# A change to a kernel

A Trainium2 kernel in raw Bass. Each change is traced through the code before it is run; then its result is given, and at the end why.

## The inputs

From the reference program:

~~~python
D_MODEL = 1024
BATCH = 1
SEQ = 512
DEPTH = 1
DEC_BATCH = 8
DEC_SEQ = 8
PAST_LEN = 4096
PAGE_SIZE = 128
D_MIX = D_MODEL
D_A = D_MIX // 2
D_B = D_MIX - D_A
GROUP_DIM = 64
N_GROUPS_A = D_A // GROUP_DIM
N_GROUPS_B = D_B // GROUP_DIM
CONV_A = 3
CONV_B = 31
IN_COLS = 3 * D_A + 2 * D_B
N_EXPERT_GROUPS = 4
EXPERTS_PER_GROUP = 8
N_EXPERTS = N_EXPERT_GROUPS * EXPERTS_PER_GROUP
TOP_K_FINE = 2
D_EXPERT = D_MODEL // 4
RMS_EPS = 1e-6
LN_EPS = 1e-5
kernel_name = "hymba_conv_hier_moe_step"
_drawn_inputs = setup_inputs
def setup_inputs(seed: int = 0) -> dict:
    key = jax.random.key(seed)
    ks = jax.random.split(key, 24)
    f32 = jnp.float32
    nrm = lambda k, shape, s: jax.random.normal(k, shape, f32) * s
    return {
        "x_prompt": nrm(ks[0], (BATCH, SEQ, D_MODEL), 1.0),
        "x_sample": nrm(ks[1], (DEC_BATCH, DEC_SEQ, D_MODEL), 1.0),
        "state_conv_a": nrm(ks[2], (DEPTH, DEC_BATCH, CONV_A - 1, D_A), 1.0),
        "state_conv_b": nrm(ks[3], (DEPTH, DEC_BATCH, CONV_B - 1, D_B), 1.0),
        "g_mix": 1.0 + nrm(ks[4], (DEPTH, D_MODEL), 0.02),
        "w_in": nrm(ks[5], (DEPTH, D_MODEL, IN_COLS), D_MODEL ** -0.5),
        "conv_a_w": nrm(ks[6], (DEPTH, CONV_A, D_A), CONV_A ** -0.5),
        "conv_b_w": nrm(ks[7], (DEPTH, CONV_B, D_B), CONV_B ** -0.5),
        "conv_b_bias": nrm(ks[8], (DEPTH, D_B), 0.02),
        "ln_g": 1.0 + nrm(ks[9], (DEPTH, D_B), 0.02),
        "ln_b": nrm(ks[10], (DEPTH, D_B), 0.02),
        "w_out": nrm(ks[11], (DEPTH, D_MIX, D_MODEL), D_MIX ** -0.5),
        "g_ffn": 1.0 + nrm(ks[12], (DEPTH, D_MODEL), 0.02),
        "w_coarse": nrm(ks[13], (DEPTH, D_MODEL, N_EXPERT_GROUPS), D_MODEL ** -0.5),
        "b_coarse": nrm(ks[14], (DEPTH, N_EXPERT_GROUPS), 0.01),
        "w_fine": nrm(ks[15], (DEPTH, N_EXPERT_GROUPS, D_MODEL, EXPERTS_PER_GROUP), D_MODEL ** -0.5),
        "b_fine": nrm(ks[16], (DEPTH, N_EXPERT_GROUPS, EXPERTS_PER_GROUP), 0.01),
        "w_gate": nrm(ks[17], (DEPTH, N_EXPERTS, D_MODEL, D_EXPERT), D_MODEL ** -0.5),
        "w_up": nrm(ks[18], (DEPTH, N_EXPERTS, D_MODEL, D_EXPERT), D_MODEL ** -0.5),
        "w_down": nrm(ks[19], (DEPTH, N_EXPERTS, D_EXPERT, D_MODEL), D_EXPERT ** -0.5),
        "g_final": 1.0 + nrm(ks[20], (D_MODEL,), 0.02),
    }
def setup_inputs(seed=0):
    import zlib
    import numpy as np
    out = dict(_drawn_inputs(seed))
    spreads = {}
    factors = {'conv_b_bias': 3.144,
     'ln_g': 8.981,
     'ln_b': 3.759,
     'b_coarse': 11.549,
     'b_fine': 13.663,
     'g_final': 25.722,
     'g_ffn': 3.09}
    for name, (base, spread) in spreads.items():
        noise = np.random.default_rng([zlib.crc32(name.encode()), seed]).standard_normal(out[name].shape)
        drawn = base * np.exp(spread * noise) if base else spread * noise
        out[name] = __import__('jax').numpy.asarray(drawn.astype(out[name].dtype))
    for name, factor in factors.items():
        out[name] = (out[name] * factor).astype(out[name].dtype)
    return out
~~~

## The kernel

This version passes the check below. Parts that the changes do not touch are left out, as marked.

~~~python
import concourse.bass as bass
from concourse import mybir
from contextlib import ExitStack
D = 1024
P = 128
KC = D // P
SEQ = 512
NS, SL = 8, 8
NTOK = SEQ + NS * SL
NT = (NTOK + P - 1) // P
TROWS = [min(P, NTOK - t * P) for t in range(NT)]
HALF = NTOK // 2
DA = 512
CC = DA // P
KA, KB = 3, 31
HA, HB = KA - 1, KB - 1
UA = HA + SEQ + NS * (HA + SL)
UB = HB + SEQ + NS * (HB + SL)
SA, SB = HA + SEQ, HB + SEQ
WA, WB = HA + SL, HB + SL
NG, EG = 4, 8
NE = NG * EG
F = 256
T = 64
NSLOT = 6
NPAIR = NE // 2
NBLK = NPAIR + NE + (2 * NTOK - NE * (T // 2 + 1)) // T
NIDX = NBLK + 4
PAD = 2048
QR = NS * HB // 2
XN_DVE = 4
RMS_EPS, LN_EPS = 1e-6, 1e-5
def build_step(nc, a, out):
    fp32, bf16 = mybir.dt.float32, mybir.dt.bfloat16
    i32, u32 = mybir.dt.int32, mybir.dt.uint32
    ALU = mybir.AluOpType
    ACT = mybir.ActivationFunctionType
    AX = mybir.AxisListType
    y_prompt, y_sample, na_p, nb_p, na_s, nb_s = out
    ctx = ExitStack()
    with ctx:
        def sb(name, shape, dt=fp32):
            return ctx.enter_context(nc.sbuf_tensor(name, shape, dt))
        def sem(name):
            return ctx.enter_context(nc.semaphore(name))
        h2_dram = nc.dram_tensor("h2_rows", (NTOK, D), fp32, kind="Internal").ap()
        y_dram = nc.dram_tensor("y_rows", (2 * NTOK, D), fp32, kind="Internal").ap()
        y_half = y_dram.rearrange("r (h d) -> (r h) d", h=2)
        PART = KC * F
        RX = sb("region_x", [P, NT * D])
        RH = sb("region_h", [P, NT * D])
        RW = sb("region_w", [P, 5 * KC * DA])
# ... lines 53 to 59 left out
        SEC = KC * DA
        sec = {n: RW[:, i * SEC:(i + 1) * SEC].rearrange("p (k n) -> p k n", k=KC)
               for i, n in enumerate(["vb", "gb", "c", "va", "b"])}
        w_out_sb = RW[:, 0:2 * SEC].rearrange("p (k n) -> p k n", k=KC)
        places = [(SLOT0, 0, SLOT0, 2 * PART),
                  (RW, 2 * SEC, RW, 2 * SEC + 2 * PART), (RW, 2 * SEC + 3 * PART, RW, 2 * SEC + 5 * PART),
                  (RW, 0, RW, 2 * PART), (z_t, 0, RW, 3 * PART),
                  (RX, D, ub_t, D)]
        slot_gu = [reg[:, lo:lo + 2 * PART] for reg, lo, _, _ in places]
        slot_dn = [reg[:, lo:lo + PART] for _, _, reg, lo in places]
        ub = ub_t[:, :].rearrange("p (c n) -> p c n", c=CC)
        ua = ua_t[:, :].rearrange("p (c n) -> p c n", c=CC)
# ... lines 72 to 91 left out
        yg = [[(SLOT0 if k == 0 else RW)[:, t * D:(t + 1) * D] for t in range(NT)] for k in range(2)]
        ident = sb("ident", [P, P])
        lnmean = sb("lnmean", [P, P])
        before = sb("before", [P, P], bf16)
        onesb = sb("onesb", [P, P], bf16)
        pst = sb("pst", [P, DA])
        prow = pst[0:KB + KA + 3, :]
        grow = sb("grow", [KC, P])
        par = sb("par", [P, CC * (KB + KA + 3)])
        gmix = sb("gmix", [P, KC])
        sa_rows = sb("sa_rows", [NS * HA, DA])
        sb_rows = sb("sb_rows", [P, 2 * DA])
        st_b = sb_rows
        xrow = sb_rows[0:T, :]
        st_p = pst
        hist_b = sb("hist_b", [P, CC * NS * HB])[:, :].rearrange("p (c n) -> p c n", c=CC)
        hist_a = sb("hist_a", [P, CC * NS * HA])[:, :].rearrange("p (c n) -> p c n", c=CC)
        wr = sb("wr", [P, KC * (NG + NE)])
        rbias = sb("rbias", [P, NG + NE])
        small = sb("small", [P, 64])
        lg = sb("lg", [P, NT * (NG + NE)])
        RTW = 900
# ... lines 114 to 122 left out
        PAIRS, ODD, LASTP = NE + 1, NE + 2, NE + 3
        eps_rms, eps_ln = small[:, 60:61], small[:, 61:62]
        carry = sb("carry", [P, 4])[:, :]
        NCON = 19 + 2 * CC
        NP = KB + KA + 3
        parv = par[:, :].rearrange("p (c n) -> p c n", c=CC)
        def wB(c, j):
            return parv[:, c, j:j + 1]
        def wA(c, j):
            return parv[:, c, KB + j:KB + j + 1]
        ps = [ctx.enter_context(nc.psum_tensor(f"bank{i}", [P, 512], fp32)) for i in range(8)]
# ... lines 134 to 136 left out
        s_rp = sem("s_rp")
        s_w = {n: sem(f"s_w_{n}") for n in ["vb", "gb", "c", "va", "b"]}
        s_w0 = sem("s_w0")
        s_wout = sem("s_wout")
        s_xr = sem("s_xr")
# ... lines 142 to 149 left out
        s_xT = sem("s_xT")
        s_hT = sem("s_hT")
        s_rstd1 = sem("s_rstd1")
        s_gT = sem("s_gT")
        s_pT = sem("s_pT")
        s_pe_par = sem("s_pe_par")
        s_chunk = sem("s_chunk")
# ... lines 157 to 170 left out
        s_zb = sem("s_zb")
        s_hist = sem("s_hist")
        s_histc = sem("s_histc")
        s_packb = sem("s_packb")
# ... lines 175 to 216 left out
        s_out = sem("s_out")
        at = [0]
        def col(n):
            at[0] += n
            return rt[:, at[0] - n:at[0]]
        iota32, iotaq, rplace = col(NE), col(NBLK), col(P + T)
        row_hi, row_lo = col(2 * NT), col(2 * NT)
# ... lines 224 to 229 left out
        eid2 = col(2 * NT).rearrange("p (t k) -> p t k", k=2)
        e4, fsel, oh4, pick, dlt = col(NG * NT), col(EG * NT), col(NG), col(NE), col(NT)
        mark = col(2)
        low32, sgn, sgnq, lower = col(2 * NT), col(2 * NT), col(2 * NT), col(2 * NT)
        rankf, rplf = col(2 * NT), col(2 * NT)
        blkf = col(2 * NT)
        assert at[0] <= RTW
        ati = [0]
        def coli(n):
            ati[0] += n
            return rti[:, ati[0] - n:ati[0]]
        ranki, rpl, qrel = coli(2 * NT), coli(2 * NT), coli(2 * NT)
        pari = rtu[:, 0:2 * NT]
        counti, nbi = coli(NE), coli(16 + NE)
        nblki, pairi, parti, rowi = coli(1), coli(1), coli(1), coli(2 * NT)
        PL = P + T
        ohr = ua_t[:, 0:2 * NT * PL].bitcast(bf16).rearrange("p (h i r) -> p h i r", h=2, i=2 * NT)
        ohe = ua_t[:, 2 * NT * PL:2 * NT * PL + 2 * NT * NE].rearrange("p (i e) -> p i e", e=NE)
        ohq = z_t[:, 2 * PART:2 * PART + NT * NBLK].bitcast(bf16).rearrange("p (i q) -> p i q", i=2 * NT)
        vrow, vtok, vge = [z_t[:, 2 * PART + (NT + i) * NBLK:2 * PART + (NT + i + 1) * NBLK] for i in range(3)]
        def two(v, t):
            return v[:, 2 * t:2 * t + 2]
        def ranks(t):
            bank = 6 + min(t, NT - 1) % 2
            return ps[bank][:, 64 + t * NE:64 + (t + 1) * NE]
        def place_rows(engine, t):
            for i in (2 * t, 2 * t + 1):
                for h, part in enumerate((row_hi, row_lo)):
                    ins = engine.tensor_scalar(ohr[:, h, i, :], rplace, rplf[:, i:i + 1], part[:, i:i + 1],
                                               ALU.is_equal, ALU.mult)
            return ins
        lgv = lg[:, :].rearrange("p (t n) -> p t n", t=NT)
        wrv = wr[:, :].rearrange("p (k n) -> p k n", k=KC)
        def sample(ap, start, width, lo, n):
            return ap[:, start:start + NS * width].rearrange("p (s w) -> p s w", s=NS)[:, :, lo:lo + n]
        block = ctx.enter_context(nc.Block())
        @block.sync
        def _(sp):
            xp, xs = a["x_prompt"][0], a["x_sample"].rearrange("s l d -> (s l) d")
            def rows_of(t):
                return xp[t * P:(t + 1) * P, :] if t < NT - 1 else xs[:, :]
            def load_x(t):
                sp.dma_start(x_in[0:TROWS[t], t, :], rows_of(t)).then_inc(s_x[t], 16)
            for t in range(NT):
                load_x(t)
            hb = a["state_conv_b"][0].rearrange("s j c -> (s j) c")
            for i in range(2):
                sp.dma_start(sb_rows[0:QR, i * DA:(i + 1) * DA], hb[i * QR:(i + 1) * QR, :]).then_inc(s_par, 16)
            cols = {"b": 0, "c": 1, "va": 2, "vb": 3, "gb": 4}
            w_in = a["w_in"][0].rearrange("(k p) n -> p k n", p=P)
            for lo, hi, done in ((0, KC // 2, s_w0), (KC // 2, KC, s_w["vb"])):
                sp.dma_start(sec["vb"][:, lo:hi, :], w_in[:, lo:hi, cols["vb"] * DA:(cols["vb"] + 1) * DA]).then_inc(done, 16)
            for n in ("gb", "c", "va", "b"):
                sp.dma_start(sec[n], w_in[:, :, cols[n] * DA:(cols[n] + 1) * DA]).then_inc(s_w[n], 16)
            parts = (a["w_gate"][0].rearrange("e (p k) f -> p e (k f)", k=KC),
                     a["w_up"][0].rearrange("e (p k) f -> p e (k f)", k=KC),
                     a["w_down"][0].rearrange("e (p c) d -> p e (c d)", c=F // P))
            def load_part(i, part, e):
                dst = slot_dn[i] if part == 2 else slot_gu[i][:, part * PART:(part + 1) * PART]
                sp.dma_start(dst, parts[part][:, bass.ds(e, 1), :].rearrange("p e n -> p (e n)"))\
                  .then_inc(s_wexp[i][part], 16)
            def load_expert(i, e):
                for part in range(3):
                    load_part(i, part, e)
            for part in range(2):
                load_part(0, part, 0)
            sp.dma_start(wrv[:, :, 0:NG], a["w_coarse"][0].rearrange("(k p) g -> p k g", p=P)).then_inc(s_rp, 16)
            for g in range(NG):
                sp.dma_start(wrv[:, :, NG + g * EG:NG + (g + 1) * EG],
                             a["w_fine"][0, g].rearrange("(k p) e -> p k e", p=P)).then_inc(s_rp, 16)
            sp.dma_start(rbias[:, 0:NG], a["b_coarse"].to_broadcast([P, NG])).then_inc(s_rp, 16)
            sp.dma_start(rbias[:, NG:NG + NE],
                         a["b_fine"].rearrange("l g e -> l (g e)").to_broadcast([P, NE])).then_inc(s_rp, 16)
            sp.wait_ge(s_chunk, 2 * CC)
            sp.dma_start(w_out_sb, a["w_out"][0].rearrange("(k p) n -> p k n", p=P)).then_inc(s_wout, 16)
            sp.wait_ge(s_chunk, 5 * CC)
            for t in range(NT):
                sp.dma_start(x1[0:TROWS[t], t, :], rows_of(t)).then_inc(s_xr, 16)
            sp.wait_ge(s_cb, 1)
            load_part(0, 2, 0)
            load_expert(1, 1)
            load_expert(2, 2)
            sp.wait_ge(s_za, CC)
            sp.wait_ge(s_zn, CC)
            load_part(5, 1, 5)
            load_part(5, 2, 5)
            sp.wait_ge(s_o, NT)
            load_expert(3, 3)
            sp.wait_ge(s_h2, NT)
            load_part(4, 0, 4)
            load_part(4, 1, 4)
            load_part(4, 2, 4)
            for i in range(2):
                sp.wait_ge(s_h2d[i], 16 * ((NT + 1 - i) // 2))
            sp.wait_ge(s_h2t, NT)
            sp.wait_ge(s_gath[0], 16)
            load_part(5, 0, 5)
            sp.wait_ge(s_tab, 1)
            def reload(it, i):
                last = sp.value_load(bound[0:1, bass.ds(it * NSLOT + (i + 1 - NSLOT), 1)],
                                     min_val=1, max_val=NBLK)
                for part in range(3):
                    if part == 0:
                        sp.wait_ge(s_gu, last)
                    if part == 2:
                        sp.wait_ge(s_down, last)
                    load_part(i, part, it * NSLOT + i)
# ... lines 337 to 348 left out
                      .then_inc(s_yg[k][t], 16)
            for t in range(NT):
                dst = y_prompt[0, t * P:(t + 1) * P, :] if t < NT - 1 else y_sample.rearrange("s l d -> (s l) d")
                sp.wait_ge(s_norm[t], 1)
                sp.dma_start(dst, x1[0:TROWS[t], t, :]).then_inc(s_out, 16)
            sp.wait_ge(s_hout, 16 * 5)
            sp.wait_ge(s_out, 16 * NT)
        @block.scalar
        def _(act):
            def rms(at, n, t, squared, done):
                act.wait_ge(squared, t + 1)
                nc.scalar.activation(small[0:n, at + 24 + t:at + 25 + t], small[0:n, at + t:at + t + 1], ACT.Sqrt,
                                     scale=1.0 / D, bias=eps_rms[0:n, :]).then_inc(done, 1)
            act.dma_start(grow[:, :], a["g_mix"][0].rearrange("(k p) -> k p", p=P)).then_inc(s_gmix, 16)
            r = 0
            for name, n in (("conv_b_w", KB), ("conv_a_w", KA)):
                act.dma_start(prow[r:r + n, :], a[name][0]).then_inc(s_par, 16)
                r += n
            for name in ("conv_b_bias", "ln_g", "ln_b"):
                act.dma_start(prow[r:r + 1, :], a[name]).then_inc(s_par, 16)
                r += 1
            act.dma_start(sa_rows[:, :], a["state_conv_a"][0].rearrange("s j c -> (s j) c")).then_inc(s_par, 16)
            act.wait_ge(s_eps, 1)
            nc.scalar.activation(small[:, 62:63], eps_rms, ACT.Sqrt)
            act.wait_ge(s_const, NCON)
            for t in range(NT):
                act.wait_ge(s_x[t], 16)
                if t:
                    act.wait_ge(s_sq1, t)
                n = TROWS[t]
                nc.scalar.activation(sqj[0:n, :], x_in[0:n, t, :], ACT.Square,
                                     accum_out=small[0:n, t:t + 1]).then_inc(s_sq1, 1)
                rms(0, n, t, s_sq1, s_rms1)
            for t in range(XN_DVE, NT):
                n = TROWS[t]
                act.wait_ge(s_rstd1, t - XN_DVE + 1)
                act.wait_ge(s_xT, t - 1)
                nc.scalar.activation(xn[0:n, t % 2, :], x_in[0:n, t, :], ACT.Copy, scale=small[0:n, 24 + t:25 + t])\
                  .then_inc(s_xn, 1)
            def evac(i, bank, dst, func):
                act.wait_ge(s_chunk, i + 1)
                for j in range(2):
                    ins = nc.scalar.activation(dst[:, j * HALF:(j + 1) * HALF], ps[2 * bank + j][:, 0:HALF], func)
                ins.then_inc(s_evac, 1)
            act.wait_ge(s_pT, 1)
            nc.scalar.activation(par[:, :], ps[1][:, 0:CC * NP], ACT.Copy)
            for c in range(CC):
                nc.scalar.activation(sample(ua[:, c, :], SA, WA, 0, HA),
                                     ps[1][:, 256 + c * NS * HA:256 + (c + 1) * NS * HA].rearrange("p (s j) -> p s j", s=NS),
                                     ACT.Copy)
                ins = nc.scalar.activation(sample(ub[:, c, :], SB, WB, 0, HB),
                                           ps[2 + c // 2][:, (c % 2) * NS * HB:(c % 2 + 1) * NS * HB]
                                           .rearrange("p (s j) -> p s j", s=NS), ACT.Copy)
            ins.then_inc(s_hist, 1)
            act.wait_ge(s_xn, NT)
            for c in range(CC):
                if c:
                    act.wait_ge(s_ub, c)
                evac(2 * c, 0, st[0], ACT.Copy)
                if c == 0:
                    nc.scalar.activation(small[:, 63:64], eps_rms, ACT.Sigmoid)
                evac(2 * c + 1, 1, st[1], ACT.Sigmoid)
            for c in range(CC):
                if c:
                    act.wait_ge(s_ua, c)
                evac(2 * CC + 3 * c, 0, st[2], ACT.Copy)
                if c == 3:
                    act.wait_ge(s_var, 1)
                    for j in range(2):
                        ins = nc.scalar.activation(rs[:, j * HALF:(j + 1) * HALF], ps[6 + j][:, 0:HALF], ACT.Sqrt, bias=eps_ln)
                    ins.then_inc(s_lnsd, 1)
                evac(2 * CC + 3 * c + 1, 1, st[3], ACT.Copy)
                if c == 1:
                    act.wait_ge(s_hist, 3)
                    nc.scalar.activation(st_p[0:HB, :], ps[6][0:HB, :], ACT.Copy)
                    nc.scalar.activation(st_b[0:QR, 0:DA], ps[7][0:QR, :], ACT.Copy).then_inc(s_histc, 1)
                if c == 3:
                    for k in range(CC):
                        act.wait_ge(s_zn, k + 1)
                        nc.scalar.activation(z[:, CC + k, :], z[:, CC + k, :], ACT.Silu,
                                             scale=parv[:, k, KB + KA + 1:KB + KA + 2],
                                             bias=parv[:, k, KB + KA + 2:KB + KA + 3]).then_inc(s_zb, 1)
                if c:
                    act.wait_ge(s_za, c)
                evac(2 * CC + 3 * c + 2, 2, st[4], ACT.Copy)
                if c == 1:
                    act.wait_ge(s_hist, 4)
                    nc.scalar.activation(st_b[0:QR, DA:2 * DA], ps[6][0:QR, :], ACT.Copy).then_inc(s_histc, 1)
                if c == 2:
                    for k in range(CC):
                        act.wait_ge(s_dev, k + 1)
                        nc.scalar.activation(sq[:, k, :], z[:, CC + k, :], ACT.Square).then_inc(s_sqb, 1)
            act.wait_ge(s_var, 1)
            act.dma_start(gffn, a["g_ffn"].to_broadcast([P, D])).then_inc(s_gf, 16)
            for t in range(NT):
# ... lines 444 to 456 left out
                for j in range(2):
                    ins = nc.scalar.activation(h2T[:, 4 * j:4 * j + 4, 0:n],
                                               ps[4 + j][:, 0:4 * n].rearrange("p (k n) -> p k n", k=4), ACT.Copy)
                ins.then_inc(s_h2T, 1)
            act.wait_ge(s_histc, 4)
            act.dma_start(gfin, a["g_final"].rearrange("(l d) -> l d", l=1).to_broadcast([P, D])).then_inc(s_gfin, 16)
            act.dma_start(nb_p[0, 0], st_p[0:HB, :]).then_inc(s_hout, 16)
            act.dma_start(na_s[0].rearrange("s j c -> (s j) c"), st_p[32:32 + NS * HA, :]).then_inc(s_hout, 16)
            act.dma_start(na_p[0, 0], st_p[64:64 + HA, :]).then_inc(s_hout, 16)
            nbs = nb_s[0].rearrange("s j c -> (s j) c")
            for i in range(2):
                act.dma_start(nbs[i * QR:(i + 1) * QR, :], st_b[0:QR, i * DA:(i + 1) * DA]).then_inc(s_hout, 16)
            act.wait_ge(s_mask, NT)
            nc.scalar.activation(e4, e4, ACT.Exp).then_inc(s_ex, 1)
# ... lines 471 to 474 left out
            def tokens_out(n):
                act.wait_ge(s_xt_ps, n)
                nc.scalar.activation(xT[:, :, :].rearrange("p k n -> p (k n)"), ps[0][:, :], ACT.Copy).then_inc(s_xt, 1)
            def block_of(q, b):
                act.wait_ge(s_gu, q * 2 + (b + 1))
                nc.scalar.activation(sg_m, ps[1][:, 0:P], ACT.Silu).then_inc(s_silu, 1)
                tokens_out(q * 2 + (b + 2))
                act.wait_ge(s_down, q * 2 + (b + 1))
                if not isinstance(q, int):
                    act.wait_ge(s_ysc[b], q * 16)
                nc.scalar.activation(yblk[b], ps[3][:, :], ACT.Copy).then_inc(s_yc, 1)
            tokens_out(1)
            for b in range(2):
# ... lines 488 to 494 left out
            for t in range(NT):
# ... lines 496 to 500 left out
                if t < NT - 1:
                    act.wait_ge(s_rstd3, t + 1)
                    nc.scalar.activation(x1[0:n, t, :], x1[0:n, t, :], ACT.Copy,
                                         scale=small[0:n, 40 + t:41 + t]).then_inc(s_scaled, 1)
        @block.gpsimd
        def _(pool):
            pool.memset(eps_rms, RMS_EPS).then_inc(s_eps, 1)
            pool.memset(ident[:, :], 0.0).then_inc(s_const0, 1)
            pool.memset(before[:, :], 1.0).then_inc(s_const0, 1)
            pool.memset(lnmean[:, :], 1.0 / DA).then_inc(s_const, 1)
            pool.memset(onesb[:, :], 1.0).then_inc(s_const, 1)
            for c in range(CC):
                pool.memset(ub[:, c, 0:HB], 0.0).then_inc(s_const, 1)
                pool.memset(ua[:, c, 0:HA], 0.0).then_inc(s_const, 1)
            pool.memset(lg[:, :], 0.0).then_inc(s_const, 1)
            pool.memset(m8, -3.0e38).then_inc(s_const, 1)
# ... lines 517 to 530 left out
            pool.wait_ge(s_const0, 2)
            pool.affine_select(out=ident[:, :], in_=ident[:, :], compare_op=ALU.not_equal, fill=1.0,
                               base=0, pattern=[[-1, P]], channel_multiplier=1).then_inc(s_const, 1)
            pool.affine_select(out=before[:, :], in_=before[:, :], compare_op=ALU.is_gt, fill=0.0,
                               base=0, pattern=[[1, P]], channel_multiplier=-1).then_inc(s_const, 1)
            pool.wait_ge(s_hist, 1)
            for c in range(CC):
                pool.wait_ge(s_evac, 2 * c + 2)
# ... lines 539 to 545 left out
                pool.tensor_copy(hist_b[:, c, :].rearrange("p (s j) -> p s j", s=NS),
                                 sample(ub[:, c, :], SB, WB, SL, HB)).then_inc(s_packb, 1)
            n3 = UA - HA
            for c in range(CC):
                pool.wait_ge(s_evac, 2 * CC + 3 * c + 2)
                pool.tensor_tensor(ua[:, c, HA:HA + SEQ], st[2][:, 0:SEQ], st[3][:, 0:SEQ], ALU.mult)
                pool.tensor_tensor(sample(ua[:, c, :], SA, WA, HA, SL),
                                   st[2][:, SEQ:NTOK].rearrange("p (s l) -> p s l", s=NS),
                                   st[3][:, SEQ:NTOK].rearrange("p (s l) -> p s l", s=NS), ALU.mult).then_inc(s_ua, 1)
                pool.wait_ge(s_ua, c + 1)
                pool.tensor_copy(hist_a[:, c, :].rearrange("p (s j) -> p s j", s=NS),
                                 sample(ua[:, c, :], SA, WA, SL, HA)).then_inc(s_packa, 1)
                base = 5 * c
                if c:
# ... lines 560 to 583 left out
            def fetch(b):
                pool.indirect_dma_start(stage[b], None, h2_dram[:, :],
                                        bass.IndirectOffsetOnAxis(ap=gcol[:, b:b + 1], axis=0),
                                        bounds_check=NTOK - 1, oob_is_err=False).then_inc(s_gath[b], 16)
# ... lines 588 to 593 left out
            def gather(g, b):
                pool.tensor_copy(gcol[:, b:b + 1], gidx[:, bass.ds(g, 1)]).then_inc(s_gi, 1)
                pool.wait_ge(s_gi, g + 1)
                pool.tensor_tensor(carry[:, 0:1], carry[:, 1:2], carry[:, 1:2], ALU.add)
                fetch(b)
            def scatter(g, b):
                pool.wait_ge(s_yc, g + 2)
                pool.tensor_copy(scol[:, b:b + 1], sidx[:, bass.ds(g, 1)]).then_inc(s_si, 1)
                pool.wait_ge(s_si, g + 1)
                pool.tensor_tensor(carry[:, 2:3], carry[:, 1:2], carry[:, 1:2], ALU.add)
                pool.indirect_dma_start(y_half, bass.IndirectOffsetOnAxis(ap=scol[:, b:b + 1], axis=0),
                                        yblk[b], None,
                                        bounds_check=4 * NTOK - 1, oob_is_err=False).then_inc(s_ysc[b], 16)
# ... lines 607 to 614 left out
            with pool.If(odd > 0):
                scatter(pairs * 2, 0)
            for t in range(NT - 1):
                pool.wait_ge(s_scaled, t + 1)
                pool.tensor_tensor(x1[:, t, :], x1[:, t, :], gfin, ALU.mult).then_inc(s_norm[t], 1)
        @block.vector
        def _(dve):
            done = [0]
            def link(ins):
                done[0] += 1
                ins.then_inc(s_dve, 1)
                dve.wait_ge(s_dve, done[0])
            dve.wait_ge(s_const, NCON)
            nc.vector.tensor_scalar(ranki, rowi, 0xFF0, None, ALU.bitwise_and)
            nc.vector.tensor_scalar(rpl, rowi, 0xF, None, ALU.bitwise_and)
            link(nc.vector.tensor_scalar(nblki, parti, 5, 1, ALU.arith_shift_right, ALU.bitwise_and))
            nc.vector.tensor_copy(row_hi, ranki)
            nc.vector.tensor_copy(row_lo, rpl)
            link(nc.vector.tensor_copy(halfp, nblki))
            def rstd(at, n, t):
                c = small[0:n, at + 24 + t:at + 25 + t]
                link(nc.vector.reciprocal(c, c))
            def gain_in(t):
                n = TROWS[t]
                dve.wait_ge(s_xT, t + 1)
                for j in range(2):
                    ins = nc.vector.tensor_tensor(hT[:, 4 * j:4 * j + 4, t * P:t * P + n],
                                                  ps[4 + 2 * (t % 2) + j][:, 0:4 * n].rearrange("p (k n) -> p k n", k=4),
                                                  gmix[:, 4 * j:4 * j + 4].unsqueeze(2).to_broadcast([P, 4, n]), ALU.mult)
                ins.then_inc(s_hT, 1)
            def norm_in(t):
                n = TROWS[t]
                dve.wait_ge(s_rms1, t + 1)
                if t >= XN_DVE:
                    c = small[0:n, 24 + t:25 + t]
                    nc.vector.reciprocal(c, c).then_inc(s_rstd1, 1)
                    return
                rstd(0, n, t)
                if t >= 2:
                    dve.wait_ge(s_xT, t - 1)
                nc.vector.tensor_scalar(xn[0:n, t % 2, :], x_in[0:n, t, :], small[0:n, 24 + t:25 + t], None,
                                        ALU.mult).then_inc(s_xn, 1)
            norm_in(0)
            dve.wait_ge(s_gT, 1)
            link(nc.vector.tensor_copy(gmix[:, :], ps[0][:, 0:KC]))
            for t in range(1, NT + 1):
                if t < NT:
                    norm_in(t)
                gain_in(t - 1)
            dve.wait_ge(s_hist, 1)
            done_conv = [0]
            def conv(ins):
                done_conv[0] += 1
                ins.then_inc(s_conv, 1)
                return done_conv[0]
            for c in range(CC):
                dve.wait_ge(s_ub, c + 1)
                zc = z[:, CC + c, 0:SEQ]
                zs = z[:, CC + c, SEQ:NTOK]
                bias = parv[:, c, KB + KA:KB + KA + 1]
                acc = (zc, conv_odd)
                even = conv(nc.vector.tensor_scalar(zc, ub[:, c, 0:SEQ], wB(c, 0), bias, ALU.mult, ALU.add))
                windows = bass.AP(ub_t, c * UB + SB, ((CC * UB, P), (WB, NS), (1, SL), (1, KB)))
                taps = parv[:, c, 0:KB].unsqueeze(1).unsqueeze(1).to_broadcast([P, NS, SL, KB])
                prod = conv(nc.vector.tensor_tensor(conv_prod.rearrange("p (s l j) -> p s l j", s=NS, l=SL),
                                                    windows, taps, ALU.mult))
                if c:
                    dve.wait_ge(s_conv, joined)
                odd = conv(nc.vector.tensor_scalar(conv_odd, ub[:, c, 1:1 + SEQ], wB(c, 1), None, ALU.mult))
                last = [even, odd]
                for j in range(2, KB):
                    dve.wait_ge(s_conv, last[j % 2])
                    last[j % 2] = conv(nc.vector.scalar_tensor_tensor(out=acc[j % 2], in0=ub[:, c, j:j + SEQ], scalar=wB(c, j),
                                                                      in1=acc[j % 2], op0=ALU.mult, op1=ALU.add))
                    if j == 2:
                        dve.wait_ge(s_conv, prod)
                        summed = conv(nc.vector.tensor_reduce(zs, conv_prod.rearrange("p (n j) -> p n j", j=KB), AX.X, ALU.add))
                    if j == 4:
                        dve.wait_ge(s_conv, summed)
                        conv(nc.vector.tensor_scalar(zs, zs, bias, None, ALU.add))
                dve.wait_ge(s_conv, last[1])
                dve.wait_ge(s_conv, last[0])
                joined = conv(nc.vector.tensor_tensor(zc, zc, conv_odd, ALU.add))
            dve.wait_ge(s_conv, done_conv[0])
            dve.wait_ge(s_hist, 2)
            def add_chunks(v, ready):
                for k in (0, 2):
                    ready(k + 2)
                    ins = nc.vector.tensor_tensor(sq[:, k, :], v(k), v(k + 1), ALU.add)
                link(ins)
                return nc.vector.tensor_tensor(sq[:, 0, :], sq[:, 0, :], sq[:, 2, :], ALU.add)
            add_chunks(lambda k: z[:, CC + k, :], lambda k: None).then_inc(s_cb, 1)
            dve.wait_ge(s_mu, 1)
            for k in range(CC):
                for j in range(2):
                    zz = z[:, CC + k, j * HALF:(j + 1) * HALF]
                    ins = nc.vector.tensor_tensor(zz, zz, ps[6 + j][:, 0:HALF], ALU.subtract)
                ins.then_inc(s_dev, 1)
            add_chunks(lambda k: sq[:, k, :], lambda k: dve.wait_ge(s_sqb, k)).then_inc(s_sqs, 1)
# ... lines 714 to 720 left out
            def logits(t):
                n = TROWS[t]
                dve.wait_ge(s_lg, t + 1)
                nc.vector.tensor_tensor(lgv[0:n, t, :], ps[6 + t % 2][0:n, 0:NG + NE], rbias[0:n, :], ALU.add).then_inc(s_lgc, 1)
# ... lines 725 to 751 left out
            def rank_sum(t):
                return nc.vector.tensor_tensor(pick2.rearrange("p (k e) -> p k e", k=2), ohe[:, 2 * t:2 * t + 2, :],
                                               ranks(t).unsqueeze(1).to_broadcast([P, 2, NE]), ALU.mult)
            def rank_of(t):
                return nc.vector.tensor_reduce(two(rankf, t), pick2.rearrange("p (k e) -> p k e", k=2), AX.X, ALU.add)
            def split(t):
                nc.vector.tensor_scalar(two(qrel, t), two(ranki, t), T.bit_length() - 1, None, ALU.arith_shift_right)
                return nc.vector.tensor_scalar(two(rpl, t), two(ranki, t), T - 1, None, ALU.bitwise_and)
            def shifted(t):
                return nc.vector.tensor_scalar(two(ranki, t), two(rankf, t), float(T // 2), None, ALU.add)
            def halve(t):
                nc.vector.tensor_tensor(two(sgnq, t), two(qrel, t), two(sgn, t), ALU.mult)
                return nc.vector.scalar_tensor_tensor(out=two(lower, t), in0=two(qrel, t), scalar=0.0, in1=two(low32, t),
                                                      op0=ALU.is_equal, op1=ALU.mult)
            def placed(t):
                return nc.vector.tensor_tensor(two(rplf, t), two(rpl, t), two(lower, t), ALU.subtract)
            def place(t):
                dve.wait_ge(s_rank, t + 1)
                rank_sum(t).then_inc(s_ranked, 1)
                dve.wait_ge(s_ranked, t + 1)
                link(rank_of(t))
                link(shifted(t))
                link(split(t))
                link(halve(t))
                placed(t).then_inc(s_place, 1)
            for t in range(NT):
# ... lines 778 to 781 left out
                for j in range(2):
                    xh = x1[0:n, t, j * 512:(j + 1) * 512]
                    lo = 0 if n > T else j * T
                    ins = nc.vector.tensor_tensor(xh, xh, ps[2 * (t % 2) + j][lo:lo + n, :], ALU.add)
                ins.then_inc(s_x1, 1)
                dve.wait_ge(s_rms2, t + 1)
# ... lines 788 to 793 left out
                if t == 0:
                    dve.wait_ge(s_hist, 5)
                    nc.vector.tensor_copy(st_p[64:64 + HA, :], ps[6][0:HA, :]).then_inc(s_histc, 1)
                    dve.wait_ge(s_hist, 6)
                    nc.vector.tensor_copy(st_p[32:32 + NS * HA, :], ps[7][0:NS * HA, :]).then_inc(s_histc, 1)
                else:
                    logits(t - 1)
# ... lines 801 to 860 left out
            def move(q, b):
                dve.wait_ge(s_gath[b], q * 16 + 16)
                if not isinstance(q, int) or b:
                    dve.wait_ge(s_xt_ps, q * 2 + b)
                nc.vector.tensor_copy(xrow.rearrange("r (k p) -> r k p", k=KC),
                                      stage[b].rearrange("r (p k) -> r k p", k=KC)).then_inc(s_mv, 1)
            def block_of(q, b):
                dve.wait_ge(s_silu, q * 2 + (b + 1))
                nc.vector.tensor_tensor(hid, sg_m, ps[1][:, P:2 * P], ALU.mult).then_inc(s_hid, 1)
                dve.wait_ge(s_hT_ps, q * 2 + (b + 1))
                nc.vector.tensor_copy(hidT, ps[2][:, 0:P]).then_inc(s_hidT, 1)
                move(q + 1, b)
            dve.wait_ge(s_hout, 16 * 5)
            move(0, 0)
            move(0, 1)
            with nc.vector.Fori(0, pairs) as q:
                for b in range(2):
                    block_of(q, b)
            with nc.vector.If(odd > 0):
                block_of(pairs, 0)
            dve.wait_ge(s_gfin, 16)
            def rstd_out(t):
                c = small[0:TROWS[t], 40 + t:41 + t]
                dve.wait_ge(s_rms3, t + 1)
                nc.vector.reciprocal(c, c).then_inc(s_rstd3, 1)
            for t in range(NT):
                n = TROWS[t]
                xt = x1[0:n, t, :]
                for k in range(2):
                    dve.wait_ge(s_yg[k][t], 16)
                    ins = nc.vector.scalar_tensor_tensor(out=xt, in0=yg[k][t][0:n, :],
                                                         scalar=w12[0:n, k * NT + t:k * NT + t + 1],
                                                         in1=xt, op0=ALU.mult, op1=ALU.add)
                    if k == 0:
                        ins.then_inc(s_fin1, 1)
                        if t:
                            rstd_out(t - 1)
                        dve.wait_ge(s_fin1, t + 1)
                ins.then_inc(s_fin, 1)
            rstd_out(NT - 1)
            dve.wait_ge(s_rstd3, NT)
            nc.vector.scalar_tensor_tensor(out=xt, in0=xt, scalar=small[0:n, 40 + t:41 + t], in1=gfin[0:n, :],
                                           op0=ALU.mult, op1=ALU.mult).then_inc(s_norm[t], 1)
        @block.tensor
        def _(pe):
            mm = nc.tensor.matmul
            tr = nc.tensor.transpose
            pe.wait_ge(s_const, NCON)
            def keep_busy(n):
                for _ in range(n):
                    mm(ps[5][:, :], onesb[:, :], ident[:, :].bitcast(bf16)[:, 0:2 * P].unsqueeze(1)
                       .to_broadcast([P, 2, 2 * P]), start=True, stop=True)
            keep_busy(8)
            pe.wait_ge(s_gmix, 16)
            tr(ps[0][:, 0:KC], grow[:, :], ident[0:KC, 0:KC]).then_inc(s_gT, 1)
            def params():
                pe.wait_ge(s_par, 16 * 8)
                for c in range(CC):
                    cs = slice(c * P, (c + 1) * P)
                    tr(ps[1][:, c * NP:(c + 1) * NP], prow[:, cs], ident[0:NP, 0:NP])
                    tr(ps[1][:, 256 + c * NS * HA:256 + (c + 1) * NS * HA], sa_rows[:, cs], ident[0:NS * HA, 0:NS * HA])
                    for i in range(2):
                        at = (c % 2) * NS * HB + i * QR
                        ins = tr(ps[2 + c // 2][:, at:at + QR], sb_rows[0:QR, i * DA + c * P:i * DA + (c + 1) * P], ident[0:QR, 0:QR])
                ins.then_inc(s_pT, 1)
            def x_transpose(t):
                n = TROWS[t]
                pe.wait_ge(s_xn, t + 1)
                if t >= 2:
                    pe.wait_ge(s_hT, t - 1)
                for k in range(KC):
                    ins = tr(ps[4 + 2 * (t % 2) + k // 4][:, (k % 4) * n:(k % 4 + 1) * n], xn[0:n, t % 2, k * P:(k + 1) * P],
                             ident[0:n, 0:n])
                ins.then_inc(s_xT, 1)
            def half_chunk(name, c, bank, j, ks):
                for k in ks:
                    ins = mm(ps[2 * bank + j][:, 0:HALF], sec[name][:, k, c * P:(c + 1) * P],
                             hT[:, k, j * HALF:(j + 1) * HALF], start=(k == 0), stop=(k == KC - 1))
                return ins
            def chunk(name, c, bank):
                for k in range(KC):
                    for j in range(2):
                        ins = mm(ps[2 * bank + j][:, 0:HALF], sec[name][:, k, c * P:(c + 1) * P],
                                 hT[:, k, j * HALF:(j + 1) * HALF], start=(k == 0), stop=(k == KC - 1))
                ins.then_inc(s_chunk, 1)
            for t in range(3):
                x_transpose(t)
            params()
            pe.wait_ge(s_w0, 16)
            pe.wait_ge(s_hT, 3)
            half_chunk("vb", 0, 0, 0, range(KC // 2))
            pe.wait_ge(s_w["vb"], 16)
            half_chunk("vb", 0, 0, 0, range(KC // 2, KC))
            for t in range(3, NT):
                x_transpose(t)
            pe.wait_ge(s_hist, 1)
            pe.wait_ge(s_hT, NT)
            half_chunk("vb", 0, 0, 1, range(KC)).then_inc(s_chunk, 1)
            pe.wait_ge(s_w["gb"], 16)
            chunk("gb", 0, 1)
            for c in range(1, CC):
                for i, name in enumerate(("vb", "gb")):
                    pe.wait_ge(s_evac, 2 * c + i - 1)
                    chunk(name, c, i)
            def rows_out(bank, n, src):
                for c in range(CC):
                    ins = tr(ps[bank][0:n, c * P:(c + 1) * P], src(c), ident[:, :])
                ins.then_inc(s_hist, 1)
            for c in range(CC):
                for i, name in enumerate(("c", "va", "b")):
                    if c == 0:
                        pe.wait_ge(s_w[name], 16)
                        if i < 2:
                            pe.wait_ge(s_evac, 2 * CC - 1 + i)
                        else:
                            pe.wait_ge(s_hist, 1)
                    else:
                        pe.wait_ge(s_evac, 2 * CC + 3 * (c - 1) + i + 1)
                    chunk(name, c, i)
                    if (c, i) == (1, 0):
                        pe.wait_ge(s_packb, CC)
                        rows_out(6, HB, lambda c: ub[:, c, SEQ:SEQ + HB])
                        rows_out(7, QR, lambda c: hist_b[:, c, 0:QR])
                    if (c, i) == (1, 2):
                        pe.wait_ge(s_histc, 1)
                        rows_out(6, QR, lambda c: hist_b[:, c, QR:2 * QR])
                    if (c, i) == (2, 2):
                        pe.wait_ge(s_histc, 2)
                        pe.wait_ge(s_cb, 1)
                        for j in range(2):
                            ins = mm(ps[6 + j][:, 0:HALF], lnmean[:, :], sq[:, 0, j * HALF:(j + 1) * HALF],
                                     start=True, stop=True)
                        ins.then_inc(s_mu, 1)
                    if (c, i) == (3, 0):
                        pe.wait_ge(s_sqs, 1)
                        for j in range(2):
                            ins = mm(ps[6 + j][:, 0:HALF], lnmean[:, :], sq[:, 0, j * HALF:(j + 1) * HALF],
                                     start=True, stop=True)
                        ins.then_inc(s_var, 1)
            def output(t, j):
                n = TROWS[t]
                order = list(range(CC - 1)) + list(range(CC, KC)) + [CC - 1]
                for k in order:
                    if (t, j) == (0, 0):
                        if k == 0:
# ... lines 1006 to 1013 left out
            def h2_transpose(t):
                n = TROWS[t]
                pe.wait_ge(s_h2, t + 1)
                if t == 0:
                    pe.wait_ge(s_evac, 5 * CC)
                else:
                    pe.wait_ge(s_h2T, t)
                for k in range(KC):
                    ins = tr(ps[4 + k // 4][:, (k % 4) * n:(k % 4 + 1) * n], h2[0:n, t % 2, k * P:(k + 1) * P], ident[0:n, 0:n])
                ins.then_inc(s_h2t, 1)
            def logits(t):
                n = TROWS[t]
                pe.wait_ge(s_h2T, t + 1)
                if t >= 2:
                    pe.wait_ge(s_lgc, t - 1)
                    pe.wait_ge(s_ranked, t - 1)
                else:
                    pe.wait_ge(s_histc, 4)
                for k in range(KC):
                    ins = mm(ps[6 + t % 2][0:n, 0:NG + NE], h2T[:, k, 0:n], wrv[:, k, :], start=(k == 0), stop=(k == KC - 1))
                ins.then_inc(s_lg, 1)
            def rank(t):
                pe.wait_ge(s_mask, t + 1)
                for v in ((t, NT) if t == NT - 1 else (t,)):
                    for u in range(t + 1):
                        n = TROWS[u]
                        ins = mm(ranks(v), (before if u == v else onesb)[0:n, :],
                                 maskb[0:n, u * NE:(u + 1) * NE], start=(u == 0), stop=(u == t))
                ins.then_inc(s_rank, 1)
# ... lines 1043 to 1045 left out
            for t in range(NT):
# ... lines 1047 to 1065 left out
                if t == 0:
                    pe.wait_ge(s_packa, CC)
                    rows_out(6, HA, lambda c: ua[:, c, SEQ:SEQ + HA])
                    rows_out(7, NS * HA, lambda c: hist_a[:, c, :])
                else:
                    logits(t - 1)
# ... lines 1072 to 1089 left out
            H = T // 2
            def tokens(k0, k1):
                for k in range(k0, k1):
                    ins = tr(ps[0][:, k * T:(k + 1) * T], xrow[:, k * P:(k + 1) * P], ident[0:T, 0:T])
                return ins
            def block_of(g, halves, turn):
# ... lines 1096 to 1111 left out
                pe.wait_ge(s_hid, g + 1)
                tr(ps[2][:, 0:P], hid, ident[:, :]).then_inc(s_hT_ps, 1)
                tokens(KC // 2, KC).then_inc(s_xt_ps, 1)
                pe.wait_ge(s_hidT, g + 1)
# ... lines 1116 to 1150 left out
_INS = ["x_prompt", "x_sample", "state_conv_a", "state_conv_b", "g_mix", "w_in", "conv_a_w", "conv_b_w",
        "conv_b_bias", "ln_g", "ln_b", "w_out", "g_ffn", "w_coarse", "b_coarse", "w_fine", "b_fine",
        "w_gate", "w_up", "w_down", "g_final"]
_OUTS = [(1, SEQ, D), (NS, SL, D), (1, 1, HA, DA), (1, 1, HB, DA), (1, NS, HA, DA), (1, NS, HB, DA)]
def kernel(**inputs):
# ... lines 1156 to 1161 left out
    for name in _INS:
        v = _np.ascontiguousarray(inputs[name])
        arrays[f"in_{name}"] = v
        args[name] = nc.dram_tensor(f"in_{name}", v.shape, _mybir.dt.from_np(v.dtype), kind="ExternalInput").ap()
    for i, shape in enumerate(_OUTS):
        outs.append(nc.dram_tensor(f"out_{i}", shape, _mybir.dt.float32, kind="ExternalOutput").ap())
# ... lines 1168 to 1171 left out
~~~

## The check

Each version is built for the chip and then run in the instruction-level simulator with its race detector on. The run must end, and the outputs must be finite and agree with the reference within bounds. A version can fail by a data race, a semaphore race, a deadlock, NaN or inf, wrong values, a read of memory that it has not written, or a refusal by the build. The simulator fills memory that was never written with NaN and refuses most reads of bytes that still belong to an earlier tile.

## Change 1, to the kernel above

~~~diff
--- before.py
+++ after.py
@@ -272,13 +272,15 @@
                 sp.dma_start(x_in[0:TROWS[t], t, :], rows_of(t)).then_inc(s_x[t], 16)
             for t in range(NT):
                 load_x(t)
+            cols = {"b": 0, "c": 1, "va": 2, "vb": 3, "gb": 4}
+            w_in = a["w_in"][0].rearrange("(k p) n -> p k n", p=P)
+            def load_vb(lo, hi, done):
+                sp.dma_start(sec["vb"][:, lo:hi, :], w_in[:, lo:hi, cols["vb"] * DA:(cols["vb"] + 1) * DA]).then_inc(done, 16)
+            load_vb(0, KC // 2, s_w0)
             hb = a["state_conv_b"][0].rearrange("s j c -> (s j) c")
             for i in range(2):
                 sp.dma_start(sb_rows[0:QR, i * DA:(i + 1) * DA], hb[i * QR:(i + 1) * QR, :]).then_inc(s_par, 16)
-            cols = {"b": 0, "c": 1, "va": 2, "vb": 3, "gb": 4}
-            w_in = a["w_in"][0].rearrange("(k p) n -> p k n", p=P)
-            for lo, hi, done in ((0, KC // 2, s_w0), (KC // 2, KC, s_w["vb"])):
-                sp.dma_start(sec["vb"][:, lo:hi, :], w_in[:, lo:hi, cols["vb"] * DA:(cols["vb"] + 1) * DA]).then_inc(done, 16)
+            load_vb(KC // 2, KC, s_w["vb"])
             for n in ("gb", "c", "va", "b"):
                 sp.dma_start(sec[n], w_in[:, :, cols[n] * DA:(cols[n] + 1) * DA]).then_inc(s_w[n], 16)
             parts = (a["w_gate"][0].rearrange("e (p k) f -> p e (k f)", k=KC),
@@ -391,10 +393,10 @@
                     ins = nc.scalar.activation(dst[:, j * HALF:(j + 1) * HALF], ps[2 * bank + j][:, 0:HALF], func)
                 ins.then_inc(s_evac, 1)
             act.wait_ge(s_pT, 1)
-            nc.scalar.activation(par[:, :], ps[1][:, 0:CC * NP], ACT.Copy)
+            nc.scalar.activation(par[:, :], ps[1][:, HALF:HALF + CC * NP], ACT.Copy)
             for c in range(CC):
                 nc.scalar.activation(sample(ua[:, c, :], SA, WA, 0, HA),
-                                     ps[1][:, 256 + c * NS * HA:256 + (c + 1) * NS * HA].rearrange("p (s j) -> p s j", s=NS),
+                                     ps[1][:, HALF + CC * NP + c * NS * HA:HALF + CC * NP + (c + 1) * NS * HA].rearrange("p (s j) -> p s j", s=NS),
                                      ACT.Copy)
                 ins = nc.scalar.activation(sample(ub[:, c, :], SB, WB, 0, HB),
                                            ps[2 + c // 2][:, (c % 2) * NS * HB:(c % 2 + 1) * NS * HB]
@@ -657,10 +659,15 @@
             norm_in(0)
             dve.wait_ge(s_gT, 1)
             link(nc.vector.tensor_copy(gmix[:, :], ps[0][:, 0:KC]))
-            for t in range(1, NT + 1):
-                if t < NT:
-                    norm_in(t)
-                gain_in(t - 1)
+            norm_in(1)
+            gain_in(0)
+            norm_in(2)
+            gain_in(1)
+            gain_in(2)
+            norm_in(3)
+            norm_in(4)
+            gain_in(3)
+            gain_in(4)
             dve.wait_ge(s_hist, 1)
             done_conv = [0]
             def conv(ins):
@@ -917,8 +924,8 @@
                 pe.wait_ge(s_par, 16 * 8)
                 for c in range(CC):
                     cs = slice(c * P, (c + 1) * P)
-                    tr(ps[1][:, c * NP:(c + 1) * NP], prow[:, cs], ident[0:NP, 0:NP])
-                    tr(ps[1][:, 256 + c * NS * HA:256 + (c + 1) * NS * HA], sa_rows[:, cs], ident[0:NS * HA, 0:NS * HA])
+                    tr(ps[1][:, HALF + c * NP:HALF + (c + 1) * NP], prow[:, cs], ident[0:NP, 0:NP])
+                    tr(ps[1][:, HALF + CC * NP + c * NS * HA:HALF + CC * NP + (c + 1) * NS * HA], sa_rows[:, cs], ident[0:NS * HA, 0:NS * HA])
                     for i in range(2):
                         at = (c % 2) * NS * HB + i * QR
                         ins = tr(ps[2 + c // 2][:, at:at + QR], sb_rows[0:QR, i * DA + c * P:i * DA + (c + 1) * P], ident[0:QR, 0:QR])
@@ -945,7 +952,6 @@
                 ins.then_inc(s_chunk, 1)
             for t in range(3):
                 x_transpose(t)
-            params()
             pe.wait_ge(s_w0, 16)
             pe.wait_ge(s_hT, 3)
             half_chunk("vb", 0, 0, 0, range(KC // 2))
@@ -953,10 +959,11 @@
             half_chunk("vb", 0, 0, 0, range(KC // 2, KC))
             for t in range(3, NT):
                 x_transpose(t)
-            pe.wait_ge(s_hist, 1)
+            params()
             pe.wait_ge(s_hT, NT)
             half_chunk("vb", 0, 0, 1, range(KC)).then_inc(s_chunk, 1)
             pe.wait_ge(s_w["gb"], 16)
+            pe.wait_ge(s_hist, 1)
             chunk("gb", 0, 1)
             for c in range(1, CC):
                 for i, name in enumerate(("vb", "gb")):
~~~

### Trace

1. The hunks in order.
 - SP: the first half of `sec["vb"]` (RW, `s_w0`) is issued before the two `sb_rows` loads (`s_par`). The second half (`s_w["vb"]`) stays after them.
 - ACT: `par` and the `ua` history are read from `ps[1]` at `HALF` and `HALF + CC * NP` instead of 0 and 256.
 - DVE: the norm/gain loop is written out, and `gain_in(2)` now precedes `norm_in(3)`.
 - PE `params()`: the bank 1 transposes write the new columns.
 - PE: `params()` moves from after `x_transpose(2)` to after `x_transpose(4)`.
 - PE: `pe.wait_ge(s_hist, 1)` moves from before `half_chunk("vb", 0, 0, 1, ...)` to just before `chunk("gb", 0, 1)`.

2. SP loads. `load_vb(0, 4, s_w0)` adds 16 to `s_w0`, and `load_vb(4, 8, s_w["vb"])` adds 16 to its own semaphore. PE waits for 16 on each. `s_par` still gets two increments from SP, then 2 + 3 + 1 from ACT, so 8 * 16 = 128 matches `16 * 8`. No wait stands between the moved DMAs, and the destinations RW and `sb_rows` are separate tensors. The early DMA overwrites nothing that had been loaded first. `cols`, `w_in` and `sec` are defined before use. This closes.

3. Column sizes. NTOK = 576, so HALF = 288. NP = 31 + 3 + 3 = 37, so CC * NP = 148. `par` occupies columns 288 to 436. The `ua` history occupies 436 + 4 * 16 = up to 500, which is within 512. For c = 0 the writer uses 288:325 and 436:452; for c = 3 it uses 399:436 and 484:500. The ACT reads use the same bounds, so bytes and names match. Banks 2 and 3 keep their old columns: (c % 2) * 240 + i * 120, ending at 480. This closes.

4. DVE order, by hand. Could the written-out sequence deadlock? `norm_in(1)` and `norm_in(2)` wait for `s_rms1` at 2 and 3, and the latter also for `s_xT` at 1. `gain_in(0)`, `(1)` and `(2)` wait for `s_xT` at 1, 2 and 3, which need `s_xn` at 1, 2 and 3, all incremented earlier on DVE. `x_transpose(2)` also needs `s_hT >= 1`, given by `gain_in(0)`. PE then waits for `s_hT` at 3, which `gain_in(2)` supplies without anything from tile 3. `norm_in(3)` waits for `s_xT >= 2`, already met, and writes xn slot 1, last read by `x_transpose(1)`. `norm_in(4)` gives `s_rstd1` = 1. ACT then waits for `s_xT >= 3` and writes xn slot 0, read last by `x_transpose(2)`. `x_transpose(3)` needs `s_xn` 4 and `s_hT` 2; `x_transpose(4)` needs `s_xn` 5 and `s_hT` 3. Every wait is reachable.

5. Can ACT's `s_xn` increment stand in for that of `norm_in(3)`? ACT waits for the reciprocal of `norm_in(4)`, issued on DVE after the scaling of tile 3. The Trainium skill's PSUM page calls the VectorE queue strict FIFO, and this pair keeps its relative order. The fourth increment is therefore tile 3's. This closes.

6. The moved `params()`. ACT waits `act.wait_ge(s_pT, 1)` only after its tile 4 scaling, whose increment is what `x_transpose(4)` needs before `params()`. There is no cycle: ACT scaling, `x_transpose(4)`, `params`, `s_pT`, ACT copies, `s_hist` = 1. DVE waits for `s_hist` only after `gain_in(4)`, which needs `s_xT` 5, incremented before `params()`. The accumulation in bank 0 has finished by then, and `params()` does not write bank 0. Banks 4 to 7 are touched only by the x transposes and their gains. This closes.

7. The moved wait. After `params()`, PE runs `pe.wait_ge(s_hT, NT)` and then `half_chunk("vb", 0, 0, 1, range(KC))`, which writes `ps[2 * 0 + 1][:, 0:288]`, that is bank 1, all 128 partitions, eight matmuls. ACT, released by `s_pT` = 1, reads `ps[1][:, 288:436]` into `par`, then 436:500 in four pieces interleaved with reads of banks 2 and 3. Is there an order between those reads and the matmuls? The old code had `pe.wait_ge(s_hist, 1)` here, and the last ACT copy increments it. Now that wait comes only after the half chunk.

8. Does `s_hT >= 5` cover it indirectly? Its fifth increment is from `gain_in(4)`, which waits for `s_xT` 5, incremented by `x_transpose(4)` before `params()` even starts. DVE waits for nothing from ACT's parameter copies before that increment. ACT's `s_xn` increment also precedes its `s_pT` wait. No path leads from ACT's reads to the half chunk.

9. Timing. DVE can finish `gain_in(4)` while PE is doing the 16 parameter transposes. The end of `params()` then releases ACT, and PE may go straight to bank 1. The two start nearly together, so an overlap is likely as well as permitted.

10. Do the disjoint columns save it? The bytes do not meet: 0:288 against 288:500. The first matmul's `start=True` clears written-bits over the whole bank, not data, so ACT's values would not be altered by that clear. But the Trainium skill's PSUM page says that a TensorE write and a ScalarE read on one bank and quadrant at once collide even at disjoint columns, that colliding reads mostly return wrong data, and that protection must go by bank × quadrant. Both accesses cover all four quadrants of bank 1. The suspicion becomes a bank conflict.

11. Remaining places. `chunk("gb", 0, 1)` writes banks 2 and 3 after `s_hist` 1, so ACT's reads there are finished. `chunk("vb", 1, 0)` reaches bank 1 again after `s_evac` 1, later on ACT than the parameter copies. The evacuation of bank 1 waits for `s_chunk` 1. These are ordered.

12. Weighing. Shapes, counts and the DVE order hold, and no deadlock or unwritten read appears. The fault met first is in bank 1: ACT reads the parameter columns while PE writes the second half of the vb product, with no semaphore between them. The forecast is a race report for a PSUM bank conflict at that point.

Verdict before the run: it fails with a data race (chance of passing: 8 in 100).

### Result

The version failed with a data race.

~~~text
PsumBankConflict: PSUM bank conflict (core 0): Activation READ(bank1) and the earlier PE WRITE(bank1) both use PSUM bank 1, partitions 0-31, and nothing orders them: the earlier instruction is PE instruction #81 and engine Activation is only synchronized with PE instructions through #73.
Prior Instruction I-1873 :  PE Matmult out=[dt.float32@bank1_set:[[512, 128], [1, 288]]] in=[dt.float32@region_h_set+4320:[[5120, 128], [1, 288]], dt.float32@region_w_set+3584:[[20480, 128], [1, 128]]] start_tensor_calc=False stop_tensor_calc=True tile_size=(128, 128) tile_position=(0, 0)  update:S[s_chunk]++1
Current Instruction I-385 : ACT Activation wait:S[s_pT]>=1 out=[dt.float32@par_set:[[148, 128], [1, 148]]] in=[dt.float32@bank1_set+288:[[512, 128], [1, 148]], 0, 1, 0] func=ActivationFunctionType.Copy 
~~~

## Trying a fix

Step 7 found it: PE #81, the stop matmul of `half_chunk("vb", 0, 0, 1, ...)`, writes bank 1 columns 0:288. I-385 reads 288:436, synchronized only through PE #73. `s_hist` must be awaited before that half chunk; this also covers `chunk("gb", 0, 1)`.

~~~diff
--- before.py
+++ after.py
@@ -961,8 +961,8 @@
                 x_transpose(t)
             params()
+            pe.wait_ge(s_hist, 1)
             pe.wait_ge(s_hT, NT)
             half_chunk("vb", 0, 0, 1, range(KC)).then_inc(s_chunk, 1)
             pe.wait_ge(s_w["gb"], 16)
-            pe.wait_ge(s_hist, 1)
             chunk("gb", 0, 1)
             for c in range(1, CC):
~~~

The last history copy on ACT increments `s_hist` after all its reads of banks 1 to 3, so bank 1 is free when the half chunk begins. No cycle arises: those copies need only `s_pT`, given by `params()` before the wait. The later load order, DVE order and new columns stay. A fault hidden behind the first, perhaps in left-out aliases of RW, is the remaining risk; it looks small, since the printed waits all close. Chance of passing: 92 in 100.

The patched version passed the check.

The run confirms that the report is gone and that no second fault shows; the patched version was not run on a chip. The patch cures the fault and gives up the overlap of the half chunk with ACT's copies, so the new columns no longer serve it. "left-out aliases of RW" was a guess.

## Why change 1 failed

The deciding rule, stated by the Trainium skill's PSUM page, orders engines by bank and quadrant, not by column. In the passing kernel `pe.wait_ge(s_hist, 1)` protected bank 1, because the last ACT history copy increments `s_hist`; `pe.wait_ge(s_hT, NT)` concerns only DVE's gains. A chip would be harmed if the two accesses overlap: a collision error and mostly wrong reads.

The trace in hindsight. The forecast was right. Steps 7, 8 and 10 decided it. Step 6 says "Banks 4 to 7 are touched only by the x transposes and their gains"; `keep_busy(8)` also writes `ps[5][:, :]`, on PE and before them, so its conclusion stands. The counts of steps 2, 3 and 9 hold on recount: 8 increments of `s_par`, columns 436:500, 16 parameter transposes. Step 9's timing is an estimate. The pass of the patched version bears out that the moved wait was the fault; no left-out line was needed.

To carry over. When a wait is moved past an instruction that accesses PSUM, check every bank it reads or writes against the other engines' reads and writes that the wait used to cover and nothing else orders, by bank and quadrant even where the columns are disjoint.
